# A change to a kernel

A Trainium2 kernel in Tile. Each change is traced through the code before it is run; then its result is given, and at the end why.

## The inputs

From the reference program:

~~~python
D_MODEL = 1024
BATCH = 1
SEQ = 1024
DEPTH = 1
GRID_W = 64
CTX_LEN = 256
SSD_HEADS = 16
SSD_HEAD_DIM = 64
SSD_INNER = SSD_HEADS * SSD_HEAD_DIM
SSD_GROUPS = 2
SSD_STATE = 128
SSD_CONV = 5
SSD_CHUNK = 128
SSD_XBC = SSD_INNER + 2 * SSD_GROUPS * SSD_STATE
SSD_COLS = SSD_XBC + 2 * SSD_HEADS
FFT_GROUPS = 4
FFT_GROUP_DIM = 128
FFT_WIDTH = FFT_GROUPS * FFT_GROUP_DIM
GMLP_GROUPS = 4
GMLP_GROUP_DIM = 128
GMLP_WIDTH = GMLP_GROUPS * GMLP_GROUP_DIM
GMLP_CHUNK = 128
N_BRANCH = 3
D_FF = 2816
FFN_CONV = 3
EPS = 1e-6
OFF_DT = SSD_XBC
OFF_Z = SSD_COLS
OFF_FFT = OFF_Z + SSD_INNER
OFF_GMLP = OFF_FFT + FFT_WIDTH
OFF_GATE = OFF_GMLP + 2 * GMLP_WIDTH
IN_COLS = OFF_GATE + N_BRANCH * D_MODEL
IN_SPLIT = (OFF_DT, OFF_Z, OFF_FFT, OFF_GMLP, OFF_GATE)
kernel_name = "hybrid_ssd_fnet_gmlp_convffn_dit"
_first_inputs = setup_inputs
_narrow_inputs = setup_inputs
~~~

The reference program's inputs, by name, type and shape:

~~~text
x: float32 [1, 1024, 1024]
c: float32 [1, 1024]
ctx: float32 [1, 256, 1024]
c_ctx: float32 [1024]
w_mod: float32 [1, 1024, 6144]
b_mod: float32 [1, 6144]
norm1_w: float32 [1, 1024]
w_in: float32 [1, 1024, 7200]
ssd_conv_w: float32 [1, 5, 1536]
ssd_conv_b: float32 [1, 1536]
ssd_a_log: float32 [1, 2, 16]
ssd_dt_bias: float32 [1, 2, 16]
ssd_d: float32 [1, 16]
ssd_norm_w: float32 [1, 1024]
gmlp_w_s: float32 [1, 4, 128, 128]
gmlp_b_s: float32 [1, 4, 128]
w_ssd_o: float32 [1, 1024, 1024]
w_fft_o: float32 [1, 512, 1024]
w_gmlp_o: float32 [1, 512, 1024]
w_out: float32 [1, 1024, 1024]
norm2_w: float32 [1, 1024]
ffn_w_up: float32 [1, 1024, 5632]
ffn_conv_w: float32 [1, 3, 5632]
ffn_conv_b: float32 [1, 5632]
ffn_w_down: float32 [1, 2816, 1024]
final_norm_w: float32 [1024]
~~~

## The kernel

This version passes the check below. Parts that the changes do not touch are left out, as marked.

~~~python
import math
from contextlib import ExitStack, nullcontext
import concourse.bass as bass
import concourse.tile as tile
from concourse import mybir
from concourse._compat import with_exitstack
F32 = mybir.dt.float32
F32R = mybir.dt.float32r
AF = mybir.ActivationFunctionType
ALU = mybir.AluOpType
AX = mybir.AxisListType
P = 128
# ... lines 13 to 17 left out
NCH = L // P
# ... lines 19 to 27 left out
def hybrid_block_kernel(ctx: ExitStack, tc: tile.TileContext, a, dbg=None):
    nc = tc.nc
    V, S, G, PE, SY = nc.vector, nc.scalar, nc.gpsimd, nc.tensor, nc.sync
    def pool(name, bufs=1, **kw):
# ... lines 32 to 39 left out
    dram = pool("dram", space=bass.MemoryType.DRAM)
    def ps_big(name):
        return psm.tile([P, 1024], F32, tag="mm", name=name)
    def ps_small(name, tag="c"):
        return pss.tile([P, 512], F32, tag=tag, name=name)
# ... lines 45 to 48 left out
    def bc(ap, shape):
        return ap.broadcast_to(shape)
# ... lines 51 to 57 left out
    ident, ones = cst[:, 0, :], cst[:, 1, :]
# ... lines 59 to 98 left out
    S.activation(sc_, cvec, AF.Tanh, scale=0.5)
# ... lines 100 to 102 left out
    S.activation(csp[:, :, 0:2], sc_, AF.Copy)
# ... lines 104 to 110 left out
    def wsplit(src, shape, name, lo_eng=None, raw=None):
# ... lines 112 to 114 left out
        r = wpool.tile([P, n], F32, tag="w", name=name + "r") if raw is None else raw
        h = wpool.tile([P, n], F32R, tag="w", name=name + "h")
        l = wpool.tile([P, n], F32R, tag="w", name=name + "l")
        if src is not None:
            SY.dma_start(r.rearrange("p (k c) -> p k c", k=shape[1]), src)
        S.activation(h, r, AF.Copy)
# ... lines 121 to 126 left out
    def mm3(outs, w, xs, nk, start=True, stop=True, k0=0):
        wh, wl = w
        for k in range(nk):
            xh, xl = xs(k0 + k)
            st, sp = start and k == 0, stop and k == nk - 1
            for o, sl in outs:
                PE.matmul(o, wh[:, k, :], xh[:, sl], start=st, stop=False)
            for o, sl in outs:
                PE.matmul(o, wh[:, k, :], xl[:, sl], start=False, stop=False)
            for o, sl in outs:
                last_op["mm"] = PE.matmul(o, wl[:, k, :], xh[:, sl], start=False, stop=sp)
    def f32(t):
        return t.bitcast(F32)
    def halves(ps):
        return [(ps[:, 0:512], slice(0, 512)), (ps[:, 512:1024], slice(512, 1024))]
    def split(src, hi, lo, lo_eng=None):
        S.activation(hi, src, AF.Copy)
        return (lo_eng or G).tensor_tensor(lo, src, hi.bitcast(F32), op=ALU.subtract)
    last_op = {}
    def rstd_bcast(ss, n, dim, out, diag, tags, name, scale=1.0):
# ... lines 147 to 150 left out
        for i, tg in enumerate(tags):
# ... lines 152 to 154 left out
            V.tensor_tensor(dg.rearrange("p (n c) -> p n c", n=m), bc(ident.unsqueeze(1), [P, m, P]),
                            bc(r_[:, 4 * i:4 * i + m].unsqueeze(2), [P, m, P]), op=ALU.mult)
            ps = ps_small(f"rb{name}{i}", tg)
            last_op["PE"] = PE.matmul(ps[:, 0:w_], ones, dg, start=True, stop=True)
            if out is not None:
                S.activation(out[:, 512 * i:512 * i + w_], ps[:, 0:w_], AF.Copy)
        return ps[:, 0:w_]
    def tok_sums(ps, src, n, c0=0):
        for t in range(n):
            PE.matmul(ps[:, c0 + t:c0 + t + 1], src[:, t * P:(t + 1) * P], ones[:, 0:1], start=True, stop=True)
    psx = ps_small("psx", "c")
# ... lines 166 to 175 left out
    tok_sums(psx, qx[0], NCH)
    ssx = psx[:, 0:NCH]
    rbx = tpool.tile([P, L], F32, tag="tmp", name="rbx", bufs=1)
    dgx = tpool.tile([P, L], F32, tag="zz", name="dgx", bufs=1)
    with tc.high_priority(offset=CHAIN):
        rstd_bcast(ssx, NCH, float(D), rbx, dgx, ("y", "c2"), "x")
    hch = ctxp.tile([P, KT, LC], F32R, name="hch")
    hcl = ctxp.tile([P, KT, LC], F32R, name="hcl")
    pssc = ps_small("pssc", "c")
# ... lines 185 to 191 left out
    for t in range(2):
        for k in range(2):
            PE.matmul(pssc[:, t:t + 1], qc[0][0][:, k, t * P:(t + 1) * P], ones[:, 0:1], start=k == 0, stop=k == 1)
# ... lines 195 to 198 left out
    psmod = ps_small("psmod", "t")
    mods = const.tile([P, KT, 2, 2], F32, name="mods")
    crow = [p_[0:4, 256:512] for p_ in (psmod, ps_small("psrow", "c"))]
    mrt = s2.tile([4, 2, 256], F32, tag="CT", name="mrow")
    mrow = [mrt[:, i, :] for i in range(2)]
    def mod_rows(k):
        for i in range(2):
            wm = wm0[k][i]
            wh = s2.tile([P, 4, 256], F32R, tag="BT", name=f"wmh{k}{i}")
            wl = s2.tile([P, 4, 256], F32R, tag="Bt", name=f"wml{k}{i}")
            S.activation(wh, wm, AF.Copy)
            (G if i == 0 and k > 1 else V).tensor_tensor(wl, wm, f32(wh), op=ALU.subtract)
            for r in range(4):
                for q in range(2):
                    PE.matmul(crow[k % 2], csp[:, 4 * i + r, :], (wh, wl)[q][:, r, :], start=i + r + q == 0,
# ... lines 214 to 216 left out
    Hr = [dram.tile([P, L], F32, name=f"Hr{k}") for k in range(KT)]
# ... lines 218 to 220 left out
    for k in range(KT):
        mod_rows(k)
        with tc.high_priority(offset=CHAIN):
            for s_ in range(2):
                o = 4 * k + 2 * s_
                PE.matmul(psmod[:, o:o + 2], mrow[k % 2][:, s_ * P:(s_ + 1) * P], sel, start=True, stop=True)
            V.tensor_tensor(mods[:, k], psmod[:, 4 * k:4 * k + 4].rearrange("p (s v) -> p s v", s=2),
                            bc(bmod[:, k:k + 9:8].unsqueeze(2), [P, 2, 2]), op=ALU.add)
            V.scalar_tensor_tensor(mods[:, k, 1], mods[:, k, 1], 1.0, bc(n1w[:, k:k + 1], [P, 2]),
# ... lines 230 to 244 left out
        S.activation(xk, xk, AF.Identity, bias=shl)
        with tc.issue_after(last_op["h"].ins):
            SY.dma_start(Hr[k], xk)
    with tc.issue_after(last_op["h"].ins):
        V.tensor_scalar(cw, cw, 0.5, None, op0=ALU.mult)
        V.tensor_scalar(cb_, cb_, 0.5, None, op0=ALU.mult)
        S.activation(aneg, aneg, AF.Exp)
# ... lines 252 to 255 left out
        S.activation(acc, ps, AF.Identity, bias=cb_[:, t:t + 1], scale=cw[:, t, 2:3])
# ... lines 257 to 261 left out
    def silu_half(dst, acc, tmp):
        S.activation(tmp, acc, AF.Tanh)
        V.scalar_tensor_tensor(dst, tmp, 1.0, acc, op0=ALU.add, op1=ALU.mult)
    def dt_chain(src, n, pl, nm, keep):
        w_ = n * 32
        psd = ps_small("psdt" + nm, "t")
        for t in range(n):
            PE.transpose(out=psd[:, t * 64:t * 64 + 64], in_=src[:, t * P:(t + 1) * P], identity=ident[0:64, 0:64])
# ... lines 270 to 273 left out
        V.tensor_tensor(u, p3[:, :, 0, :], bc(dtb.unsqueeze(1), sh), op=ALU.add)
        V.tensor_tensor(u, u, p3[:, :, 1, :], op=ALU.add)
        V.scalar_tensor_tensor(w, u, -1.0, u, op0=ALU.mult, op1=ALU.max)
        S.activation(w, w, AF.Exp, scale=-1.0)
# ... lines 278 to 289 left out
        V.tensor_tensor(la, dt, bc(aneg.unsqueeze(1), sh), op=ALU.mult)
        psc = ps_small("pscum" + nm, "c")
        pst = ps_small("pstot" + nm, "c2")
        pc3 = psc[:, 0:w_].rearrange("p (n h) -> p n h", n=n)
        PE.matmul(psc[:, 0:w_ // 2], mge, la[:, :, 0:16], start=True, stop=True)
        PE.matmul(psc[:, w_ // 2:w_], mle, la[:, :, 16:32], start=True, stop=True)
        PE.matmul(pst[:, 0:w_], ones, la.rearrange("p n h -> p (n h)"), start=True, stop=True)
# ... lines 297 to 302 left out
        pt3 = pst[:, 0:w_].rearrange("p (n h) -> p n h", n=n)
        V.tensor_tensor(wd, pt3, r, op=ALU.subtract)
        S.activation(wd, wd, AF.Exp)
        V.tensor_tensor(wd, wd, dt, op=ALU.mult)
        S.activation(et, pt3, AF.Exp)
        return dt, cum, wd, et, r
    Std = dram.tile([2, 2, P, 512], F32, name="Std")
    wdt = ctxp.tile([P, KT, 64], F32R, name="wdt")
    S.activation(wdt[:, :, 0:32], wdr, AF.Copy)
    G.tensor_tensor(wdt[:, :, 32:64], wdr, f32(wdt)[:, :, 0:32], op=ALU.subtract)
    def dt_mm(outs, xs):
        for k in range(KT):
            for q in range(2):
                for o, sl in outs:
                    PE.matmul(o, wdt[:, k, :], xs(k)[q][:, sl], start=k + q == 0, stop=k + q == KT)
    def ctx_dt():
        ps = ps_small("psdc", "y")
        dt_mm([(ps[0:64, 0:LC], slice(0, LC))], hc)
        s_ = ctxp.tile([64, LC], F32, tag="acc", name="dtc_s", bufs=2)
        S.activation(s_, ps[0:64, 0:LC], AF.Copy)
        _, _, wd, et, _ = dt_chain(s_, 2, ctxp, "c", ctxp)
        return wd, et
    def latent_dt():
        ps = [ps_small(f"psdl{q}", ("c", "c2")[q]) for q in range(2)]
        dt_mm([(ps[q][0:64, :], slice(512 * q, 512 * q + 512)) for q in range(2)], hx)
        s_ = tpool.tile([64, L], F32, tag="tmp", name="dt_s", bufs=1)
        for q in range(2):
            S.activation(s_[:, 512 * q:512 * q + 512], ps[q][0:64, :], AF.Copy)
        return dt_chain(s_, NCH, ddp, "l", sp)
    cm = []
    def ctx_post(t, ps):
        Xc, Bc = cm[0:2]
        acc_ = ctxp.tile([P, LC], F32, tag="acc", name=f"cacc{t}", bufs=2)
        tmp_ = ctxp.tile([P, LC], F32, tag="tmp", name=f"ctmp{t}", bufs=2)
        conv5(ps[:, 0:LC], LC, t, acc_)
        silu_half(acc_, acc_, tmp_)
        pst_ = ps_small(f"pstc{t}", "t")
        for i in range(2):
            PE.transpose(out=pst_[:, i * P:(i + 1) * P], in_=acc_[:, i * P:(i + 1) * P], identity=ident)
        pv = pst_[:, 0:2 * P].rearrange("p (c x) -> p c x", c=2)
        dst = Xc[:, :, t * P:(t + 1) * P] if t < 8 else Bc[:, :, t - 8, :]
        S.activation(dst, pv, AF.Copy)
    def ctx_tile(t, wt=None):
        wt = wt or win(T_XBC + t, f"wc{t}")
        ps = ps_small(f"psc{t}", ("y", "c")[t % 2])
        mm3([(ps[:, 0:LC], slice(0, LC))], wt, hc, KT)
        ctx_post(t, ps)
    def ctx_state(g):
        Xc, Bc, xws, st = cm
        for d_ in range(2):
            order = (0, 1) if d_ == 0 else (1, 0)
            o = d_ * 16 + g * 8
            pss_ = []
            for c in order:
                xw = xws[:, c].rearrange("p (h q) -> p h q", h=8)
                V.tensor_tensor(xw, Xc[:, c, g * 512:(g + 1) * 512].rearrange("p (h q) -> p h q", h=8),
                                bc(wdc[:, c, o:o + 8].unsqueeze(2), [P, 8, 64]), op=ALU.mult)
                p_ = ps_small(f"pS{g}{d_}{c}", "c" if c == order[0] else "c2")
                PE.matmul(p_, Bc[:, c, g, :], xws[:, c], start=True, stop=True)
                pss_.append(p_)
            V.tensor_tensor(st.rearrange("p (h q) -> p h q", h=8), pss_[0].rearrange("p (h q) -> p h q", h=8),
                            bc(etc_[:, order[1], o:o + 8].unsqueeze(2), [P, 8, 64]), op=ALU.mult)
            V.tensor_tensor(st, st, pss_[1], op=ALU.add)
            SY.dma_start(Std[d_, g], st)
    Xd = [dram.tile([NCH, P, 512], F32, name=f"Xd{g}") for g in range(2)]
    Ud = [dram.tile([P, L], F32, name=f"Ud{g}") for g in range(4)]
    Fd = [dram.tile([P, L], F32, name=f"Fd{g}") for g in range(4)]
    yacc, scr = {}, {}
    def xbc_mm(t, ctx_too=False):
        if t in wraw:
            with tc.high_priority(offset=PRE):
                wt = wsplit(None, [P, KT, P], f"wx{t}", raw=wraw[t])
        else:
            with tc.issue_after(last_op["hh"].ins):
                wt = win(T_XBC + t, f"wx{t}")
        ps = ps_big(f"psx{t}")
        mm3(halves(ps), wt, hx, KT)
        if not ctx_too:
            return ps, None
        pc = ps_small(f"psc{t}", "y")
        mm3([(pc[:, 0:LC], slice(0, LC))], wt, hc, KT)
        return ps, pc
    def xbc_post(t, ps, dst):
        ac = tpool.tile([P, L], F32, tag="acc", name=f"acc{t}")
        conv5(ps, L, t, ac)
        tm = tpool.tile([P, L], F32, tag="tmp", name=f"tmp{t}", bufs=1)
        silu_half(ac if dst is None else dst, ac, tm)
        return ac
    def tok_major(src, nm, dst, tags=("t", "t")):
        for i in range(2):
            p_ = ps_small(f"pst{nm}{i}", tags[i])
            for c in range(4):
                PE.transpose(out=p_[:, c * P:(c + 1) * P], in_=src[:, (4 * i + c) * P:(4 * i + c + 1) * P],
                             identity=ident)
            S.activation(dst[:, 4 * i:4 * i + 4, :], p_.rearrange("p (c x) -> p c x", c=4), AF.Copy)
    def f_tile(g):
        wt = win(T_F + g, f"wf{g}")
        ps = ps_big(f"psf{g}")
        mm3(halves(ps), wt, hx, KT)
        f_ = tpool.tile([P, L], F32, tag="tmp", name=f"fs{g}", bufs=1)
        S.activation(f_, ps, AF.Copy)
        SY.dma_start(Fd[g], f_)
    def bc_tiles(g):
        return (s2.tile([P, L], F32, tag="BT", name=f"BT{g}"), s2.tile([P, NCH, P], F32, tag="Bt", name=f"Bt{g}"),
                s2.tile([P, L], F32, tag="CT", name=f"CT{g}"))
    def x_tile(g, i, ctx_too=False):
        t = 4 * g + i
        ps, pc = xbc_mm(t, ctx_too)
        ac = xbc_post(t, ps, None)
        if ctx_too:
            ctx_post(t, pc)
        y = yacc[g]
        S.activation(y[:, i, :], ac, AF.Copy, scale=ssdd[:, t:t + 1])
        xt_ = tpool.tile([P, NCH, P], F32, tag="tmp", name=f"xt{t}", bufs=1)
        tok_major(ac, f"x{t}", xt_, ("t", "c2" if ctx_too else "t"))
        SY.dma_start(Xd[g].rearrange("c p x -> p c x")[:, :, i * P:(i + 1) * P], xt_)
    def group_in(g, fill=()):
        fill = list(fill)
        def filler():
            if fill:
                fill.pop(0)()
        BT, Bt, CT = bc_tiles(g)
        xbc_post(8 + g, xbc_mm(8 + g)[0], BT)
        tok_major(BT, f"b{g}", Bt)
        filler()
        xbc_post(10 + g, xbc_mm(10 + g)[0], CT)
        filler()
        yacc[g] = mpool.tile([P, 4, L], F32, tag="m", name=f"yacc{g}")
        for i in range(4):
# ... lines 432 to 444 stand in the diff
        rv = Rd[c, o:o + 8, :].rearrange("(i j) q -> j i q", j=2)
        for j in range(2):
            SY.dma_start(r[64 * j:64 * j + 64], rv[j].partition_broadcast(64))
        S.activation(r, r, AF.Exp)
        return r
    def y_view(g, c):
        return yacc[g][:, :, c * P:(c + 1) * P]
    def y_off(g, c, d_, st, CT, eng):
        ro = decay_rows(c, d_, g)
        po = ps_small(f"po{d_}{g}{c}", ("c", "c2")[d_])
        for i in range(4):
            PE.matmul(po[:, i * P:(i + 1) * P], st[:, i * P:(i + 1) * P], CT[:, c * P:(c + 1) * P],
                      start=True, stop=True)
        t = scr[d_, g][:, 0:512].rearrange("p (i q) -> p i q", i=4)
        V.tensor_tensor(t, po.rearrange("p (i q) -> p i q", i=4), ro, op=ALU.mult)
        yv = y_view(g, c)
        eng.tensor_tensor(yv, yv, t, op=ALU.add)
    def state_step(st, X, c, d_, g, Bt):
        o = d_ * 16 + g * 8
        xw = scr[d_, g][:, 512:1024].rearrange("p (h q) -> p h q", h=8)
        G.tensor_tensor(xw, X.rearrange("p (h q) -> p h q", h=8),
                        bc(wdl[:, c, o:o + 8].unsqueeze(2), [P, 8, 64]), op=ALU.mult)
        p_ = ps_small(f"pS{d_}{g}{c}", ("c", "c2")[d_])
        PE.matmul(p_, Bt[:, c, :], xw.rearrange("p h q -> p (h q)"), start=True, stop=True)
        ns = s2.tile([P, 512], F32, tag=f"st{d_}", name=f"st{d_}{g}{c}")
        G.tensor_tensor(ns.rearrange("p (h q) -> p h q", h=8), st.rearrange("p (h q) -> p h q", h=8),
                        bc(etl[:, c, o:o + 8].unsqueeze(2), [P, 8, 64]), op=ALU.mult)
        last_op["state"] = V.tensor_tensor(ns, ns, p_, op=ALU.add)
        return ns
    def xload(g, c, nm):
        X = s3.tile([P, 512], F32, tag="X" + nm, name=f"X{nm}{g}{c}", bufs=2 if nm == "f" else 1)
        SY.dma_start(X, Xd[g][c])
        return X
    def ssd_group(g, BT, Bt, CT):
        st0 = []
        for d_ in range(2):
            st0.append(s2.tile([P, 512], F32, tag=f"st{d_}", name=f"st{d_}{g}i"))
            SY.dma_start(st0[d_], Std[d_, g])
# ... lines 483 to 500 stand in the diff
            S.activation(cb, pcb[:, 0:P], AF.Copy)
# ... lines 502 to 515 stand in the diff
                V.tensor_tensor(w_, eb.rearrange("p (h q) -> p h q", h=4), bc(cb.unsqueeze(1), [P, 4, P]), op=ALU.mult)
                for h in range(4):
                    hd = (4 * hg + h) * 64
                    j = h % 2
                    i = 2 * hg + h // 2
                    PE.matmul(py[64 * j:64 * j + 64, i * P:(i + 1) * P], X[:, hd:hd + 64], w_[:, h, :],
                              start=True, stop=True)
            yv = y_view(g, c)
            V.tensor_tensor(yv, py.rearrange("p (i q) -> p i q", i=4), yv, op=ALU.add)
            if c < NCH - 1:
                stf = state_step(stf, X, c, 0, g, Bt)
            cb = NCH - 1 - c
            y_off(g, cb, 1, stb, CT, V)
            if cb > 0:
                Xb = xload(g, cb, "b")
                stb = state_step(stb, Xb, cb, 1, g, Bt)
    gi = bc_tiles(0)
    BT, Bt, CT = gi
    psb8, pc8 = xbc_mm(8, True)
    dtl, ncum, wdl, etl, cums = latent_dt()
    xbc_post(8, psb8, BT)
    cmt = mpool.tile([P, 4, L], F32, tag="m", name="ctxm")
    cm += [cmt[:, 0:2, :], cmt[:, 2, 0:512].rearrange("p (c g q) -> p c g q", c=2, g=2),
           cmt[:, 3, :].rearrange("p (c q) -> p c q", c=2), cmt[:, 2, 512:1024]]
    ctx_post(8, pc8)
    tok_major(BT, "b0", Bt, ("t", "c2"))
    with tc.issue_after(last_op["mm"].ins):
        psb10 = xbc_mm(10)[0]
# ... lines 544 to 550 stand in the diff
    S.activation(lds, lds, AF.Ln)
    V.tensor_tensor(lds, lds, cums, op=ALU.subtract)
    for i in range(4):
        PE.transpose(out=psr[:, i * P:(i + 1) * P],
                     in_=(cums, lds)[i // 2][:, 4 * (i % 2):4 * (i % 2) + 4, :].rearrange("p c h -> p (c h)"),
                     identity=ident)
    pr4 = psr.rearrange("p (i q) -> p i q", i=4)
    Rs_ = ddp.tile([P, 2, P], F32, tag="ul", name="Rs_")
    S.activation(Rs_, pr4[:, 0:2], AF.Copy)
    SY.dma_start(Rd.rearrange("(i c) h q -> (c h) i q", i=2), Rs_)
    for j in range(2):
        rh = ddp.tile([P, 2, P], F32R, tag=("rl", "t2l")[j], name=f"rh{j}")
        rl = ddp.tile([P, 2, P], F32R, tag=("ql", "lal")[j], name=f"rl{j}")
# ... lines 564 to 570 stand in the diff
        for t in ts:
            ctx_tile(t)
        if i == 1:
            wdc, etc_ = ctx_dt()
    for g in range(2):
        ctx_state(g)
    ctxp.release()
    ddp.release()
    s3 = pool("s3", bufs=2, side="right")
    neg = s3.tile([P, 2, P], F32, name="neg", bufs=1)
    V.tensor_scalar(neg, msk, -1.0, 1e30, op0=ALU.add, op1=ALU.mult)
    Rt = s3.tile([P, L], F32R, name="Rt", bufs=1)
# ... lines 583 to 588 stand in the diff
        V.tensor_scalar(fcb[:, 0:NFF], fcb[:, 0:NFF], 0.5, None, op0=ALU.mult)
        V.tensor_scalar(ssdn, ssdn, 0.5, None, op0=ALU.mult)
    gi = group_in(1, [lambda g=g: f_tile(g) for g in range(4)])
    ssd_group(1, *gi)
    s3.release()
    Sg = [[dram.tile([P, L], F32, name=f"Sg{b}{d}") for d in range(8)] for b in range(3)]
    Gm = [dram.tile([P, L], F32, name=f"Gm{g}") for g in range(4)]
    Uf = [dram.tile([P, NE + NO], F32, name=f"Uf{i}") for i in range(5)]
    psq = [ps_small("psq0", "t"), None]
    def gelu(ps, dst, nm):
        x2 = tpool.tile([P, L], F32, tag="acc", name="x2" + nm)
        S.activation(x2, ps, AF.Square)
        G.tensor_scalar(x2, x2, 0.044715, 1.0, op0=ALU.mult, op1=ALU.add)
        V.tensor_tensor(x2, x2, ps, op=ALU.mult)
        S.activation(x2, x2, AF.Tanh, scale=0.5 * GELU_C)
        V.scalar_tensor_tensor(dst, x2, 1.0, ps, op0=ALU.add, op1=ALU.mult)
    def u_tile(g):
        wt = win(T_U + g, f"wu{g}")
        ps = ps_big(f"psu{g}")
        mm3(halves(ps), wt, hx, KT)
        u_ = tpool.tile([P, L], F32, tag="tmp", name=f"us{g}", bufs=1)
        gelu(ps, u_, f"u{g}")
        SY.dma_start(Ud[g], u_)
    def z_tile(g, i, qz):
        t = 4 * g + i
        wt = win(T_Z + t, f"wz{t}")
        ps = ps_big(f"psz{t}")
        mm3(halves(ps), wt, hx, KT)
        th = tpool.tile([P, L], F32, tag="acc", name=f"th{t}")
        last_op["z"] = S.activation(th, ps, AF.Tanh, scale=0.5)
        V.scalar_tensor_tensor(th, th, 1.0, ps, op0=ALU.add, op1=ALU.mult)
        yv = yacc[g][:, i, :]
        V.tensor_tensor(yv, yv, th, op=ALU.mult)
        if i == 0:
            S.activation(qz, yv, AF.Square)
            return
        q = tpool.tile([P, L], F32, tag="tmp", name=f"yq{t}", bufs=1)
        S.activation(q, yv, AF.Square)
        (G if i % 2 else V).tensor_tensor(qz, qz, q, op=ALU.add)
        if i == 3:
            tok_sums(psq[g], qz, NCH)
    def y_norm(g, tags):
        rb = tpool.tile([P, L], F32, tag="zz", name=f"rby{g}", bufs=1)
        dg = tpool.tile([P, L], F32, tag="tmp", name=f"dgy{g}", bufs=1)
        rstd_bcast(psq[g][:, 0:NCH], NCH, 512.0, rb, dg, tags, f"y{g}", scale=0.25)
        for i in range(4):
            yv = yacc[g][:, i, :]
            V.scalar_tensor_tensor(yv, yv, ssdn[:, 4 * g + i:4 * g + i + 1], rb, op0=ALU.mult, op1=ALU.mult)
    qz = s2.tile([P, L], F32, tag="BT", name="qz0")
    for i in range(4):
        z_tile(0, i, qz)
    s2.release()
    sp.release()
    mkp.release()
    for g in range(4):
        u_tile(g)
    y_norm(0, ("c", "c2"))
    NEO = NE + NO
    gp = pool("gp", bufs=2, side="right")
    fp = pool("fp", side="right")
    tabc = fp.tile([P, P], F32, name="tabc")
    SY.dma_start(tabc, a["tabc"])
    fT = []
    for g in range(4):
        f_ = fp.tile([P, L], F32, name=f"fT{g}", tag="fT", bufs=2)
        SY.dma_start(f_, Fd[g])
        fT.append(f_)
    tabs = []
    for cs in range(2):
        tb = fp.tile([P, 4, NEO], F32, name=f"tab{cs}", tag="tab", bufs=2)
        SY.dma_start(tb, a["tabl"][cs].rearrange("l p k -> p l k"))
        tabs.append(tb)
    tp = fp.tile([P, 4, 2, 4, 64], F32, name="tp")
    tm_ = fp.tile([P, 4, 2, 4, 64], F32, name="tm")
    for g in range(4):
        psF = [ps_small(f"psF{g}{i}", ("c", "c2")[i]) for i in range(2)]
        for l_ in range(NCH):
            PE.matmul(psF[l_ // 4][:, (l_ % 4) * P:(l_ % 4 + 1) * P], fT[g][:, l_ * P:(l_ + 1) * P], tabc,
                      start=True, stop=True)
        c1 = fp.tile([P, 512], F32, name=f"c1{g}", tag="c1", bufs=2)
        S.activation(c1, psF[0], AF.Copy)
# ... lines 670 to 672 left out
        last_op["F"] = V.tensor_tensor(tm_[:, :, :, g, :], cv, pv, op=ALU.subtract)
    tpf = tp.rearrange("p l s g c -> p l (s g c)")
    tmf = tm_.rearrange("p l s g c -> p l (s g c)")
    for u in (0, 1, 4, 2, 3):
# ... lines 677 to 679 left out
        for par, (tt, c0, n) in enumerate(((tpf, 0, NE), (tmf, NE, NO))):
            ps = ps_small(f"psU{u}{par}", ("c", "c2")[par])
            for i in range(4):
                lh = tt[:, i, u * P:(u + 1) * P] if u < 4 else tt[:, i, 256:512:64]
                PE.matmul(ps[0:M, 0:n], lh, tabs[cs][:, i, c0:c0 + n], start=(i == 0), stop=(i == 3))
            S.activation(uh[0:M, c0:c0 + n], ps[0:M, 0:n], AF.Copy)
        SY.dma_start(Uf[u][0:M], uh[0:M])
    fp.release()
    def v_front(g, tag="zz"):
# ... lines 689 to 693 left out
        ps = ps_big(f"psv{g}")
# ... lines 695 to 702 left out
    def v_back(g, v_, wsT, bsb):
        vt = tpool.tile([P, NCH, P], F32, tag="tmp", name=f"vt{g}", bufs=1)
        with tc.high_priority(offset=CRIT):
            tok_major(v_, f"v{g}", vt)
            u_ = tpool.tile([P, L], F32, name=f"uT{g}", tag="acc")
            SY.dma_start(u_, Ud[g])
            for i in range(2):
                ps2 = ps_small(f"psgm{g}{i}", "y")
                for c in range(4):
                    PE.matmul(ps2[:, c * P:(c + 1) * P], vt[:, 4 * i + c, :], wsT, start=True, stop=True)
                V.scalar_tensor_tensor(vt[:, 4 * i:4 * i + 4, :], ps2.rearrange("p (c q) -> p c q", c=4), 0.5,
                                       bc(bsb.unsqueeze(1), [P, 4, P]), op0=ALU.mult, op1=ALU.add)
# ... lines 715 to 720 left out
    psq[1] = ps_small("psq1", "c")
# ... lines 722 to 727 left out
    HB = 512
    HS = (slice(0, HB), slice(HB, L))
# ... lines 730 to 738 left out
    def bt_pair(nm, in_x=None):
        i = bt_n[0] % 14
        bt_n[0] += 1
        p_, th_, tl_ = (xp, "x", "x") if (i < 6 if in_x is None else in_x) else (hpool, "h", "h")
        return (p_.tile([P, 2, HB], F32R, tag=th_, name="bh" + nm), p_.tile([P, 2, HB], F32R, tag=tl_, name="bl" + nm))
    def b_tiles(kh, nm, order=ORDER, in_x=None):
        B = {p: [] for p in ORDER}
        T = []
        for i, (p, k) in enumerate((p, k) for p in order for k in range(kh)):
            if i % 2 == 0:
                T.append(bt_pair(f"{nm}{i // 2}", None if in_x is None else p in in_x))
            h, l = T[-1]
            B[p].append((h[:, i % 2, :], l[:, i % 2, :]))
        if order is not ORDER:
            T = {p: T[2 * i:2 * i + 2] for i, p in enumerate(order)}
        return B, T
    def build(src, kh, nm, e1=None, e2=None):
# ... lines 756 to 783 left out
    def weight_tools(src0, src1, kh, nm, on_v=()):
# ... lines 785 to 789 left out
        def s_(q, x, y, op, t=None):
            t = t if t is not None else wx.tile([P, n], F32, tag="ws", name=f"S{q}{nm}", bufs=3)
            V.tensor_tensor(t, x, y, op=op)
            return t
        def put(p, ap):
            t = wpool.tile([P, 2, n], F32R, tag="w", name=f"w{p}{nm}")
            S.activation(t[:, 0, :], ap, AF.Copy)
# ... lines 797 to 799 left out
    def prod(o, w, Bp, kh, first):
        for k in range(kh):
            xh, xl_ = Bp[k]
            PE.matmul(o, w[:, 0, k, :], xh, start=first and k == 0, stop=False, skip_group_check=not first)
            PE.matmul(o, w[:, 0, k, :], xl_, start=False, stop=False, skip_group_check=not first)
            last_op["PE2"] = PE.matmul(o, w[:, 1, k, :], xh, start=False, stop=k == kh - 1,
# ... lines 806 to 823 left out
    def keep(dst, ps):
        with tc.high_priority(offset=CRIT):
            S.activation(dst, ps, AF.Copy)
# ... lines 827 to 829 left out
    def unit_steps(src0, src1, kh, B, consume, nm, side=None, on_v=()):
        w = seven_weights(src0, src1, kh, nm, on_v)
        def add(o, x, y):
            ins = unit_add(o, x, y)
            if side is not None:
# ... lines 835 to 844 left out
        Z = ps_small("z" + nm, ("c", "c2")[un[0] % 2])
# ... lines 846 to 859 left out
        if side is not None:
# ... lines 861 to 865 left out
    def sum_steps(src0, src1, kh, B, consume, nm, on_v=()):
# ... lines 867 to 875 left out
        Z = ps_small("z" + nm, ("c", "c2")[un[0] % 2])
# ... lines 877 to 891 left out
    def run_units(units):
# ... lines 893 to 895 left out
        while cur is not None:
            next(cur)
            nxt = next(units, None)
            if nxt is not None:
# ... lines 900 to 902 left out
    def last_two(args, first, on_v=()):
        st = []
        for src0, src1, kh, B, consume, nm in args:
# ... lines 906 to 912 left out
            Z = ps_small("z" + nm, ("c", "c2")[un[0] % 2])
# ... lines 914 to 932 left out
        for (src0, src1, kh, B, consume, nm), (Z, Y, p1, u2, u3) in zip(args, st):
# ... lines 934 to 975 left out
    def early_steps(src0, src1, kh, B, consume, nm, tags):
# ... lines 977 to 987 left out
        with tc.high_priority(offset=CRIT):
            S.activation(p1, X, AF.Copy)
# ... lines 990 to 998 left out
        W = ps_small("w" + nm, tags[0])
# ... lines 1000 to 1008 left out
        Z = ps_small("z" + nm, tags[1])
# ... lines 1010 to 1027 left out
    def sum_by_halves(src0, src1, kh, B, consume, nm, on_v=()):
# ... lines 1029 to 1062 left out
        Z = ps_small("z" + nm, ("c", "c2")[un[0] % 2])
# ... lines 1064 to 1080 left out
    for k in range(4):
# ... lines 1082 to 1085 left out
        def diff(q, x, y, o=None):
            o = o if o is not None else wx.tile([P, HB], F32, tag="ws", name=f"H{q}{k}", bufs=3)
# ... lines 1088 to 1114 left out
    def modulation():
# ... lines 1116 to 1118 left out
        S.activation(ct, cr, AF.Tanh, scale=0.5)
        crp = [ps_small(f"crp{i}", ("t", "y")[i]) for i in range(2)]
# ... lines 1121 to 1168 left out
    def wpair(src, nm, raw=None):
        if raw is None:
# ... lines 1171 to 1173 left out
        S.activation(t[:, 0, :], raw, AF.Copy)
# ... lines 1175 to 1197 left out
    for d in PAIRS:
# ... lines 1199 to 1209 left out
        pb = [ps_small(f"pb{d}{i}", ("c", "c2")[i]) for i in range(2)]
        for par, n in enumerate((NE, NO)):
            o, q = [(pa[par][:, 0:n], slice(0, n))], [(pb[par][:, 0:n], slice(0, n))]
            uk = lambda k: (Uh[par][k], Ul[par][k])
            mm3(o, (wh[:, 0:2], wl[:, 0:2]), uk, 2, stop=False)
            mm3(o, (w64h[:, ds].unsqueeze(1), w64l[:, ds].unsqueeze(1)),
# ... lines 1216 to 1218 left out
        S.activation(bs[:, 0:NE], pb[0][:, 0:NE], AF.Copy)
        S.activation(bs[:, NE:NEO], pb[1][:, 0:NO], AF.Copy)
# ... lines 1221 to 1235 left out
    for i, d in enumerate(PAIRS):
# ... lines 1237 to 1245 left out
        p_, th_, tl_ = (hpool, "h", "h") if d < 4 else (xp, "x", "x")
        mh[d] = p_.tile([P, L], F32R, tag=th_, name=f"mh{d}")
        ml[d] = p_.tile([P, L], F32R, tag=tl_, name=f"ml{d}")
        split(mview(d), mh[d], ml[d], V)
    xl = [mpool.tile([P, 4, L], F32, tag="m", name=f"xl{i}") for i in range(2)]
    Xs = [dram.tile([P, L], F32, name=f"Xs{d}") for d in range(8)]
# ... lines 1252 to 1266 left out
    def part_norm(qs, n, nm, tags, rb, dg):
        ps = ps_small("pn" + nm, tags[0])
# ... lines 1269 to 1271 left out
        ss = const.tile([P, NCH], F32, name=f"ss{nm}", tag="ssy", bufs=2)
# ... lines 1273 to 1330 left out
    def conv3(ps, t, ac):
        S.activation(ac, ps, AF.Identity, bias=fcb[:, t:t + 1], scale=fcw[:, t, 1:2])
        p3, a3 = ps.rearrange("p (r w) -> p r w", w=64), ac.rearrange("p (r w) -> p r w", w=64)
# ... lines 1334 to 1337 left out
    Gd = [dram.tile([P, 8, HB], F32, name=f"Gd{i}") for i in range(NFF // 2)]
    gts, aas = {}, {}
    def up_unit(j, early=None):
        def consume(r, h, src, spare):
# ... lines 1342 to 1347 left out
            else:
                ac = aa[:, HS[h]]
                conv3(src, j, ac)
                th = tpool.tile([P, HB], F32, tag="zz", name=f"ft{j}{h}", bufs=1)
                S.activation(th, ac, AF.Tanh)
                V.scalar_tensor_tensor(ac, th, 1.0, ac, op0=ALU.add, op1=ALU.mult)
# ... lines 1354 to 1359 left out
    pre = [up_unit(j, (("t", "c"), ("c2", "y"))[j]) for j in range(2)]
    for u in pre:
        next(u)
    with tc.issue_after(last_op["PE"].ins):
# ... lines 1364 to 1408 left out
    for ci, kc in enumerate(FF_CHUNKS[:-1]):
# ... lines 1410 to 1412 left out
        for i in range(0, len(seq), 2):
# ... lines 1414 to 1418 left out
            p_, th_, tl_ = (xp, "x", "x") if i < 8 and ci < 3 else (hpool, "h", "h")
            h_ = p_.tile([P, 2, HB], F32R, tag=th_, name=f"gh{ci}{i}")
            l_ = p_.tile([P, 2, HB], F32R, tag=tl_, name=f"gl{ci}{i}")
            for q in range(m):
                B[seq[i + q][0]].append((h_[:, q, :], l_[:, q, :]))
            split(r[:, 0:m, :], h_[:, 0:m, :], l_[:, 0:m, :], G if i % 6 == 4 else V)
# ... lines 1425 to 1465 left out
    def last_norm(i):
# ... lines 1467 to 1469 left out
        with tc.high_priority(offset=CHAIN):
            rbf[i] = (rb, part_norm(sums[i], n, f"f{i}", ("t", ("y", "c", "c2")[i]), None, dg))
    def last_out(i):
        rb, ps = rbf[i]
        hs = SEG[i]
        S.activation(rb, ps, AF.Copy)
        g0 = 4 if i == 0 else 6
        for k in (*range(g0, 8), *range(g0)):
            xv = xlv(k, hs, xf)
            if k >= g0:
                S.activation(xv, xv, AF.Copy, scale=nfw[:, k:k + 1])
                G.tensor_tensor(xv, xv, rb, op=ALU.mult)
            else:
                last_op["out"] = V.scalar_tensor_tensor(xv, xv, nfw[:, k:k + 1], ps, op0=ALU.mult, op1=ALU.mult)
            if k % 2:
                SY.dma_start(a["out"][k - 1:k + 1, :, hs].rearrange("k p t -> p k t"),
                             xf[k // 4][:, k % 4 - 1:k % 4 + 1, hs])
    def staggered(n):
        for i in range(n + len(tail) - 1):
            for q in range(n):
                if 0 <= i - q < len(tail):
                    next(tail[i - q])
    staggered(3)
    last_products(0)
    last_norm(0)
    staggered(2)
    last_out(0)
    with tc.issue_after(last_op["PE2"].ins):
        last_products(1)
    last_norm(1)
    last_products(2)
    with tc.issue_after(last_op["V"].ins), tc.issue_after(last_op["S"].ins):
        last_out(1)
    with tc.issue_after(last_op["out"].ins):
        last_norm(2)
    last_out(2)
    s1p.release()
    tpool.release()
    xp.release()
    wx.release()
    hpool.release()
    mpool.release()
    wpool.release()
    const.release()
    psb.release()
    pss.release()
    dram.release()
def _blocks(w, k):
    n = w.shape[1] // P
    return w.reshape(k, P, n, P).transpose(2, 1, 0, 3)
def _cols(v):
    return v.reshape(-1, P).T
def _tables():
    import numpy as np
    q = np.arange(P)
    m = np.arange(64)
    ang = 2.0 * np.pi * (np.outer(q, m) % P) / P
    tabc = np.concatenate([np.cos(ang), np.sin(ang)], axis=1)
    tabc[:, 0] = 0.5
    tabc[:, 64] = 1.0 - 2.0 * (q % 2)
    tabc /= math.sqrt(L * P)
    l_ = np.arange(512)
    k_ = np.concatenate([np.arange(0, 513, 2), [512], np.arange(1, 512, 2)])
    ang = 2.0 * np.pi * (np.outer(l_, k_) % L) / L
    tabl = np.stack([np.cos(ang), np.sin(ang)], axis=0).reshape(2, 4, P, k_.size)
    i = np.arange(P)
    cst = np.stack([np.eye(P), np.ones((P, P)), i[:, None] <= i[None, :], i[:, None] >= i[None, :]], axis=1)
    f = np.float32
    return tabc.astype(f), tabl.astype(f), cst.astype(f)
def prepare(i):
    import numpy as np
    i = {k: np.asarray(v) for k, v in i.items()}
    w_in = i["w_in"][0]
    tabc, tabl, cst = _tables()
    r = {}
    r["cvec"] = np.stack([i["c"][0].reshape(KT, P).T, i["c_ctx"].reshape(KT, P).T], axis=2)
    r["ctxT"] = i["ctx"][0].T.reshape(KT, P, LC)
    r["xT"] = i["x"][0].T.reshape(KT, P, L)
    r["consts"] = cst
    r["tabc"], r["tabl"] = tabc, tabl
    ind = np.zeros((4, 32, 8, P), np.float32)
# ... lines 1551 to 1556 stand in the diff
    r["crow"] = i["c"][0]
    r["bmod"] = _cols(i["b_mod"][0])
    r["n1w"], r["n2w"], r["nfw"] = (_cols(v) for v in (i["norm1_w"][0], i["norm2_w"][0], i["final_norm_w"]))
    r["convw"] = i["ssd_conv_w"][0].reshape(5, 12, P).transpose(2, 1, 0)
    r["convb"] = _cols(i["ssd_conv_b"][0])
    r["ssdd"] = _cols(np.repeat(i["ssd_d"][0], 64))
    r["ssdn"] = _cols(i["ssd_norm_w"][0])
    r["fconvw"] = i["ffn_conv_w"][0].reshape(3, 44, P).transpose(2, 1, 0)
    r["fconvb"] = _cols(i["ffn_conv_b"][0])
    r["dtbias"] = i["ssd_dt_bias"][0].reshape(32)
    r["alog"] = i["ssd_a_log"][0].reshape(32)
    r["win"] = np.concatenate([_blocks(w_in[:, 0:1536], KT), _blocks(w_in[:, 1568:], KT)], axis=0)
    r["wdt"] = w_in[:, 1536:1568].reshape(KT, P, 32).transpose(1, 0, 2)
    r["wso"] = _blocks(i["w_ssd_o"][0], KT)
    r["wgo"] = _blocks(i["w_gmlp_o"][0], 4)
    r["wout"] = _blocks(i["w_out"][0], KT)
    m = np.arange(64)
    wf = i["w_fft_o"][0].reshape(4, P, D)
    rows = np.stack([wf[:, m], wf[:, (P - m) % P]], axis=0)
    rows = rows.reshape(2, 2, 2 * 64, 8, P)
    r["wfo"] = rows.transpose(3, 2, 0, 1, 4)
    r["w64"] = wf[:, 64]
    r["wsT"] = i["gmlp_w_s"][0].transpose(0, 2, 1)
    r["bs"] = i["gmlp_b_s"][0]
    r["wup"] = _blocks(i["ffn_w_up"][0], KT)
    order, j0 = [], 0
    for kc in FF_CHUNKS:
        order += list(range(j0, j0 + kc, 2)) + list(range(j0 + 1, j0 + kc, 2))
        j0 += kc
    r["wdn"] = _blocks(i["ffn_w_down"][0], NFF)[:, :, order, :]
    return {k: np.ascontiguousarray(v) for k, v in r.items()}
def kernel(**inputs):
    import concourse.bacc as _bacc
    from concourse.bass_utils import run_bass_kernel_spmd as _run
    nc = _bacc.Bacc("TRN2", target_bir_lowering=False, num_devices=1)
    arrays, aps = {}, {}
    for name, v in prepare(inputs).items():
        arrays[f"in_{name}_dram"] = v
        aps[name] = nc.dram_tensor(f"in_{name}_dram", v.shape, mybir.dt.from_np(v.dtype), kind="ExternalInput").ap()
    aps["out"] = nc.dram_tensor("out_0_dram", (KT, P, L), F32, kind="ExternalOutput").ap()
    with tile.TileContext(nc, schedule_with_timeline_sim=True) as tc:
        hybrid_block_kernel(tc, aps)
    r = _run(nc, [arrays], core_ids=[0])
    return r.results[0]["out_0_dram"].reshape(D, L).T.reshape(1, L, D)
~~~

## The check

Each version is built for the chip and then run in the instruction-level simulator with its race detector on. The run must end, and the outputs must be finite and agree with the reference within bounds. A version can fail by a data race, a semaphore race, a deadlock, NaN or inf, wrong values, a read of memory that it has not written, or a refusal by the build. The simulator fills memory that was never written with NaN and refuses most reads of bytes that still belong to an earlier tile. Tile gives a tile its slot at its first write; tiles of one tag take their slots in the order in which the code first writes them, while other ready work may be reordered; a deadlock over slots is found when the kernel is built. The race detector takes semaphore waits and drains, with what follows from them, as order. Queue order serves between TensorE's matmuls and transposes, except in the row-tile case below; on another engine it does not order a compute instruction's write after an earlier compute instruction's read, whatever the distance. It also counts as data races, when nothing orders them, two engines on one PSUM bank and 32-partition quadrant, reads included; two matmuls from different row tiles of one tiling mode into one bank and quadrant; and two Pool instructions in which different Q7 cores both read or both write the same 16 partitions, the cores being counted from each operand's start partition. A wait on an engine's compute instruction covers its earlier compute instructions. Most reads of SBUF or PSUM bytes last written under another tensor's name are refused, padding included.

## Change 1, to the kernel above

~~~diff
--- before.py
+++ after.py
@@ -432,13 +432,16 @@
             x_tile(g, i)
             filler()
         return BT, Bt, CT
-    def quad(c, d_):
-        return 32 * (2 * (c % 2) + d_)
-    def exponents(E, c, d_, hg, Lt):
-        q = quad(c, d_)
-        o = E[:, 512 * d_:512 * d_ + 512]
-        PE.matmul(o, Lt[q:q + 18, c // 2, :], Rt[q:q + 18, 512 * hg:512 * hg + 512], start=False, stop=True,
+    def exponents(E, c, d_, hg):
+        S.activation(E.rearrange("p (h q) -> p h q", h=4), bc(neg[:, d_].unsqueeze(1), [P, 4, P]), AF.Copy)
+        PE.matmul(E, Lt[c // 2 % 2][:, 2 * (c % 2) + d_, :], Rt[:, 512 * hg:512 * hg + 512], start=False, stop=True,
                   skip_group_check=True)
+    def load_rows(c, g):
+        for d_ in range(2):
+            i = 2 * (c % 2) + d_
+            SY.dma_start(f32(Lt[c // 2 % 2])[32 * i:32 * i + 16, i, :],
+                         Rr[1][c, 2 * d_ + g].rearrange("l h q -> (l h) q"))
+            SY.dma_start(f32(Rt)[32 * i + 16:32 * i + 18], Rr[0][c, 2 * d_ + g].rearrange("l h q -> l (h q)"))
     def decay_rows(c, d_, g):
         r = s3.tile([P, 4, P], F32, tag="ro", name=f"ro{d_}{g}{c}")
         o = d_ * 16 + g * 8
@@ -483,18 +486,9 @@
         stf, stb = st0
         scr[0, g] = tpool.tile([P, L], F32, tag="zz", name=f"scr0{g}", bufs=1)
         scr[1, g] = s3.tile([P, L], F32, tag="scr", name=f"scr1{g}", bufs=1)
-        Lt = s3.tile([P, 4, P], F32R, tag="Lt", name=f"Lt{g}", bufs=1)
-        S.activation(Lt, bc(ones.unsqueeze(1), [P, 4, P]), AF.Copy)
-        for c in range(2):
-            for d_ in range(2):
-                for l_ in range(2):
-                    q, o = quad(c, d_) + 8 * l_, d_ * 16 + g * 8
-                    SY.dma_start(f32(Lt)[q:q + 8], Rr[1][l_, c::2, o:o + 8, :].rearrange("c h q -> h c q"))
         for c in range(NCH):
             X = xload(g, c, "f")
-            for d_ in range(2):
-                q, o = quad(c, d_), d_ * 16 + g * 8
-                SY.dma_start(f32(Rt)[q + 16:q + 18], Rr[0][:, c, o:o + 8, :].rearrange("l h q -> l (h q)"))
+            load_rows(c, g)
             pcb = ps_small(f"pcb{g}{c}", "c")
             PE.matmul(pcb[:, 0:P], BT[:, c * P:(c + 1) * P], CT[:, c * P:(c + 1) * P], start=True, stop=True)
             cb = s3.tile([P, P], F32, tag="cb", name=f"cb{g}{c}")
@@ -502,14 +496,12 @@
             y_off(g, c, 0, stf, CT, G)
             py = ps_small(f"py{g}{c}", "y")
             for hg in range(2):
-                E = ps_big(f"E{g}{c}{hg}")
-                for d_ in range(2):
-                    S.activation(E[:, 512 * d_:512 * d_ + 512].rearrange("p (h q) -> p h q", h=4),
-                                 bc(neg[:, d_].unsqueeze(1), [P, 4, P]), AF.Copy)
-                    exponents(E, c, d_, hg, Lt)
-                ef = s3.tile([P, 512], F32, tag="ef", name=f"ef{g}{c}{hg}")
-                eb = E[:, 512:1024]
-                S.activation(ef, E[:, 0:512], AF.Exp)
+                ef = s3.tile([P, 512], F32, tag="ef", name=f"ef{g}{c}{hg}", bufs=1)
+                E = ps_small(f"F{g}{c}{hg}", "t")
+                exponents(E, c, 0, hg)
+                S.activation(ef, E, AF.Exp)
+                eb = ps_small(f"E{g}{c}{hg}", "t")
+                exponents(eb, c, 1, hg)
                 S.activation(eb, eb, AF.Exp)
                 V.tensor_tensor(eb, ef, eb, op=ALU.add)
                 w_ = s3.tile([P, 4, P], F32, tag="G", name=f"G{g}{c}{hg}")
@@ -544,7 +536,7 @@
     xbc_post(10, psb10, CT)
     n2w, nfw, ssdd, ssdn, fcw, fcb = late_consts()
     Rd = dram.tile([NCH, 32, P], F32, name="Rd")
-    Rr = [dram.tile([2, NCH, 32, P], F32, name=f"Rr{i}") for i in range(2)]
+    Rr = [dram.tile([NCH, 4, 2, 8, P], F32, name=f"Rr{i}") for i in range(2)]
     psr = ps_small("psr")
     lds = ddp.tile([P, NCH, 32], F32, name="lds", tag="w" + "l")
     V.tensor_scalar(lds, dtl, 1e-37, None, op0=ALU.max)
@@ -564,7 +556,8 @@
         S.activation(rh, pr4[:, 2 * j:2 * j + 2], AF.Copy)
         V.tensor_tensor(rl, pr4[:, 2 * j:2 * j + 2], f32(rh), op=ALU.subtract)
         for q, t in enumerate((rh, rl)):
-            SY.dma_start(Rr[j][q].rearrange("(i c) h q -> (c h) i q", i=2), f32(t))
+            for i in range(2):
+                SY.dma_start(Rr[j][4 * i:4 * i + 4, :, q], f32(t)[:, i, :])
     yacc[0] = mpool.tile([P, 4, L], F32, tag="m", name="yacc0")
     for i, ts in enumerate(((9,), (4, 5), (6,), (7,))):
         x_tile(0, i, True)
@@ -583,6 +576,11 @@
     ind = s3.tile([P, L], F32, tag="scr", name="ind", bufs=1)
     SY.dma_start(ind, a["ind"])
     S.activation(Rt, ind, AF.Copy)
+    Lt = [s3.tile([P, 4, P], F32R, name=f"Lt{i}", bufs=1) for i in range(2)]
+    ltc = s3.tile([P, 4, P], F32, tag="ef", name="ltc", bufs=1)
+    SY.dma_start(ltc, a["ltc"])
+    for i in range(2):
+        S.activation(Lt[i], ltc, AF.Copy)
     ssd_group(0, *gi)
     with tc.issue_after(last_op["state"].ins):
         V.tensor_scalar(fcw[:, 0:NFF, :], fcw[:, 0:NFF, :], 0.5, None, op0=ALU.mult)
@@ -1551,6 +1549,10 @@
     for h in range(8):
         ind[:, [h, h + 8], h] = 1.0
     r["ind"] = ind.reshape(P, L)
+    ltc = np.zeros((4, 32, 4, P), np.float32)
+    for q in range(4):
+        ltc[q, 16:18, q] = 1.0
+    r["ltc"] = ltc.reshape(P, 4, P)
     wm = i["w_mod"][0]
     r["wmod0"] = wm[:, 0:2048].reshape(KT, P, 2, KT, P).transpose(3, 1, 0, 2, 4).reshape(KT, P, KT, 2 * P)
     r["wmod1"] = wm[:, 2048:].reshape(D, 4, KT, P).transpose(1, 2, 3, 0)
~~~

### Trace

1. The hunks in order.
 - `quad` goes. `exponents` now writes the mask and runs a matmul over all 128 rows. `load_rows` fills `Lt` and `Rt` per chunk.
 - `ssd_group` loses its `Lt` tile and the row loads, and calls `load_rows(c, g)`.
 - `E` moves from `ps_big` (tag "mm", two banks) to two one-bank `ps_small` tiles of tag "t". `ef` gets bufs=1.
 - `Rr` becomes [NCH, 4, 2, 8, P], and its stores are split over `i`.
 - `Lt` becomes a list of two tiles filled from `ltc` (tag "ef").
 - `prepare` makes `ltc` [P, 4, P].

2. Is `Rr` indexed consistently? Partition p of `rh` is (c h) with c in 0..3 and h in 0..31. The store goes to `Rr[j][4 * i:4 * i + 4, :, q]`, whose order is c, block, h8, q, with 4*4*8*128 = 65536 elements. The source `f32(t)[:, i, :]` holds 128*128 = 65536. Old h = 16*d_ + 8*g + h8, so the block is 2*d_ + g, which is what `load_rows` reads. The two sides have different ranks. Nothing printed shows a rule against this, and the merged walks agree in order.

3. Does the 128-row contraction equal the old 18-row one? For c=0, d_=0: i=0, so rows 0..15 of `Lt[0][:, 0]` hold (l h) values and rows 16, 17 hold ones from `ltc`. All other rows of that block are zero. `Rt` has the indicators at [h, h+8] of every quadrant, and rows 16, 17 hold the current l rows. For c=3, d_=1: i=3, rows 96..111 and 112..113, tile `Lt[1]`. For c=7, i is 2 and 3, `Lt[1]` again. Each block i receives data only in its own quadrant, so foreign rows keep their zeros. `Rt` is fully written from `ind` first. The algebra holds.

4. Are the reloads ordered? At c=4, `load_rows` rewrites `Lt[0]` blocks 0 and 1, last read by the matmuls of c=0. At c=2, `Rt` rows 16..17 are rewritten after the reads of c=0 and c=1. These are accesses to named tiles, so the framework records the write-after-read and emits waits. The same covers group 1, which reuses the tiles. `ltc` fills one "ef" slot of 2 KiB and is read by two copies before the first `ef` is written. Closed.

5. Can tag "t" deadlock? Per hg: F is written, multiplied and read by Exp into `ef`, then `eb` takes a slot. `eb` is last read by the product into `w_`, and the next F follows. With one slot, F is released after `S.activation(ef, E, AF.Exp)`, which needs nothing from `eb`. With bufs=1, `ef` is released by the add, before the next `ef`. No cycle appears. Engine accesses to each bank are serialised by the data dependencies.

6. Does the accumulating matmul still accumulate? `exponents` writes the mask by `S.activation(... AF.Copy)` and then issues `PE.matmul(E, ..., start=False, stop=True`. The Trainium skill's PSUM page states that ScalarE writes neither set nor clear the written-bits, and that a matmul without the first flag adds only where the bit is set and overwrites elsewhere. The mask survives only if each of the 512 columns already has its bit set by earlier TensorE work in that physical bank.

7. What held that in the old code? `ps_big` banks were last used by `mm3(halves(ps), ...)`: start at k=0 over all 512 columns of each bank, then accumulation. All bits were set in all four quadrants. E's own matmuls also covered 512 columns and cleared nothing.

8. Which bits does a tag "t" bank have before group 0? In code order the last users are `x_tile(0, 3, True)`, then `ctx_tile(7)`, whose `ctx_post` takes `pst_` on "t". It runs two transposes, columns 0:128 and 128:256. The skill page describes packed transposes as "all with psum_accumulate_flags=0x1", harmless because nothing accumulates, and says the flag clears the bits of the whole 2 KiB bank. Transpose 0 clears the bank and sets 0:128. Transpose 1 clears the bank and sets 128:256. Bits 0:128 and 256:512 are then clear. `ctx_state` uses "c" and "c2", so it does not touch this bank.

9. The first trip, g=0, c=0, hg=0, d_=0: the copy writes 0 or -1e30 into F. The matmul adds in columns 128:256 only, and in 0:128 and 256:512 it overwrites the mask. Heads 0, 2 and 3 lose their causal mask. `ef` then holds the exponentials of the unmasked differences on the forbidden side, and these enter `w_` and `py`. That matmul sets all 512 bits, so `eb` in the same bank is right afterwards. If "t" has more slots, each one's first use shows a similar loss.

10. Does group 1 repeat it? `group_in(1, ...)` runs `x_tile(1, 3)`, then `f_tile` as filler. `tok_major(ac, ..., ("t", "t"))` makes four transposes per bank, c=0..3. Only columns 384:512 keep bits. The first F of group 1 loses the mask in three heads out of four.

11. Could the flag on a transpose be absent? `PE.transpose` has no start argument in the printed lines. The skill's account of packed transposes carries the flag. Without it `tok_major` would have to add onto old data in every bank with bits set, and the passing transposes overwrite correctly. So the flag is there.

12. Finite or not? The forbidden exponents are positive sums of |a|*dt over up to 127 tokens of a chunk. Passing 88 would overflow to inf, but the `alog` and `dtbias` values are left out. Smaller sums give large finite errors in chunk 0 of both groups, and the norm rescales them.

13. Weighing: indexing, slots and orders close. The lost mask happens on every schedule, because the order of tag "t" writers is fixed, and no race or unwritten read precedes it. The forecast is wrong values in y. Overflow is the second possibility, dependent on inputs not printed.

Verdict before the run: it gives wrong values (chance of passing: 10 in 100).

### Result

The version produced NaN or inf.

~~~text
NonfiniteError: dt.float32@F000_1728_set:[[512, 128], [1, 512]]_acted has 22124 nonfinite elements, 33.758544921875%
~~~

## Trying a fix

Steps 8, 9 and 12 found it: `F000` is F for g=0, c=0, hg=0. Three unmasked heads have 3*8128 = 24384 forbidden entries, and 22124 of 65536 being nonfinite fits overflow in most. Seeding the mask by a starting matmul holds in every slot.

~~~diff
--- before.py
+++ after.py
@@ -434,5 +434,5 @@
         return BT, Bt, CT
     def exponents(E, c, d_, hg):
-        S.activation(E.rearrange("p (h q) -> p h q", h=4), bc(neg[:, d_].unsqueeze(1), [P, 4, P]), AF.Copy)
+        PE.matmul(E, ident, bc(neg[:, d_].unsqueeze(1), [P, 4, P]), start=True, stop=True)
         PE.matmul(E, Lt[c // 2 % 2][:, 2 * (c % 2) + d_, :], Rt[:, 512 * hg:512 * hg + 512], start=False, stop=True,
                   skip_group_check=True)
~~~

The identity matmul clears and sets the bits of all 512 columns and writes 0 or -1e30, so the next matmul adds everywhere, in both groups and any slot of tag "t". Queue order serves between the two. The new risks are a refusal of the repeated mask as a moving operand or of fp32 followed by float32r in one bank, and a fault in the row loads that the overflow hid. The `la[:, :, 0:16]` matmul shows that a three-dimensional operand builds. Chance of passing: 80 in 100.

The patched version passed the check.

The run confirms that the seeding matmul removes the nonfinite values; it does not test group 1 alone, and the patched version was not run on a chip. The patch cures the fault: each mask is added to wherever the tile lies. It gives up the ScalarE mask copy for an fp32 TensorE matmul in each call of `exponents`. One 512-column matmul with `start=True` before each group is another place, untested, and enough if tag "t" has one slot.

## Why change 1 failed

The deciding rule is from the Trainium skill's PSUM page: ScalarE writes do not set the written-bits, and a matmul without the first flag adds only where a bit is set. Before the change E lay in `ps_big` banks, whose bits `mm3` had set over all columns. By the skill page a chip keeps the same bits and would lose the mask too.

The trace in hindsight. Steps 6 to 9 reached the cause. Steps 12 and 13 chose the wrong symptom: "Smaller sums give large finite errors" was ranked above overflow without any estimate. The values of `alog` and `dtbias` are not printed, so the size could not be proved, but the printed lines leaned towards inf. The mask is applied before `AF.Exp`. A forbidden exponent grows with the distance between tokens, up to 127. An average of about 0.7 per token already passes 88 at the far corner, before the logarithm of dt is counted, and a single inf is enough for the check. Step 12 calls the exponents plain sums of |a|*dt and leaves out that logarithm, which `lds` adds; this does not change the cause.

The count fits this: 22124 / 3 is about 7375 per head, close to the 7381 elements at distance 7 or more. If the three heads are alike, that suggests roughly 13 per token, since 88 / 7 is about 12.6.

Step 10's second loss, in group 1, was never seen, because the first one stopped the check. 

Two smaller statements of the trace are false, and neither changes its conclusion. In step 2 the products are miscounted: 4*4*8*128 and 128*128 are both 16384, not 65536, so the two sides still match. In step 10 no `f_tile` follows `x_tile(1, 3)`: the four fillers are used up by the call after `x_tile(1, 1)`. They write only "mm" banks, so tag "t" is unaffected.

To carry over. If a lost mask feeds an Exp, estimate the unmasked exponent against 88 before choosing between wrong values and inf.
